# A change to a kernel

A Trainium2 kernel in Tile. Each change is traced through the code before it is run; then its result is given, and at the end why.

## The inputs

From the reference program:

~~~python
D_MODEL = 1024
BATCH = 1
SEQ = 1024
DEPTH = 2
DEC_BATCH = 8
DEC_SEQ = 16
PAST_LEN = 512
CHUNK = 64
HEAD_DIM = 64
Q_BLOCK = 128
H_A = 8
FORGET_BIAS_INIT = 3.0
H_B = 8
B_LEFT_CHUNKS = 8
B_REL_CLIP = 128
H_C = 16
HKV_C = 2
G_C = H_C // HKV_C
WINDOW = 128
C_LEFT_CHUNKS = WINDOW // CHUNK
T5_BUCKETS = 32
T5_MAX_DIST = 128
D_FF = -(-8 * D_MODEL // (3 * 256)) * 256
EPS = 1e-6
N_EVEN = (DEPTH + 1) // 2
N_ODD = DEPTH // 2
W_A = H_A * HEAD_DIM
W_B = H_B * HEAD_DIM
EVEN_IN = 3 * W_A + 3 * W_B + H_A
ODD_IN = (H_C + 2 * HKV_C) * HEAD_DIM
kernel_name = 'fox_chunkband_swa_sink_stream_step'
_drawn_inputs = setup_inputs
def setup_inputs(seed: int = 0) -> dict:
    key = jax.random.key(seed)
    ks = iter(jax.random.split(key, 32))
    def nrm(shape, scale=1.0):
        return jax.random.normal(next(ks), shape, jnp.float32) * scale
    lb = min(B_LEFT_CHUNKS * CHUNK, PAST_LEN)
    lc = min(C_LEFT_CHUNKS * CHUNK, PAST_LEN)
    return {
        'x_prompt': nrm((BATCH, SEQ, D_MODEL)),
        'x_sample': nrm((DEC_BATCH, DEC_SEQ, D_MODEL)),
        'cache_a_k': nrm((N_EVEN, DEC_BATCH, PAST_LEN, H_A, HEAD_DIM)),
        'cache_a_v': nrm((N_EVEN, DEC_BATCH, PAST_LEN, H_A, HEAD_DIM)),
        'cache_a_logf': jax.nn.log_sigmoid(FORGET_BIAS_INIT + nrm((N_EVEN, DEC_BATCH, PAST_LEN, H_A))),
        'cache_b_k': nrm((N_EVEN, DEC_BATCH, lb, H_B, HEAD_DIM)),
        'cache_b_v': nrm((N_EVEN, DEC_BATCH, lb, H_B, HEAD_DIM)),
        'cache_c_k': nrm((N_ODD, DEC_BATCH, lc, HKV_C, HEAD_DIM)),
        'cache_c_v': nrm((N_ODD, DEC_BATCH, lc, HKV_C, HEAD_DIM)),
        'norm_mix': 1.0 + nrm((DEPTH, D_MODEL), 0.05),
        'norm_ffn': 1.0 + nrm((DEPTH, D_MODEL), 0.05),
        'norm_final': 1.0 + nrm((D_MODEL,), 0.05),
        'w_in_even': nrm((N_EVEN, D_MODEL, EVEN_IN), D_MODEL ** -0.5),
        'b_forget': FORGET_BIAS_INIT + nrm((N_EVEN, H_A), 0.5),
        'rel_bias_b': nrm((N_EVEN, 2 * B_REL_CLIP + 1, H_B), 0.1),
        'w_out_even': nrm((N_EVEN, W_A + W_B, D_MODEL), (W_A + W_B) ** -0.5),
        'w_in_odd': nrm((N_ODD, D_MODEL, ODD_IN), D_MODEL ** -0.5),
        'sinks_c': nrm((N_ODD, H_C), 0.5),
        'w_out_odd': nrm((N_ODD, H_C * HEAD_DIM, D_MODEL), (H_C * HEAD_DIM) ** -0.5),
        't5_bias': nrm((T5_BUCKETS, H_C), 0.1),
        'w_ffn_in': nrm((DEPTH, D_MODEL, 2 * D_FF), D_MODEL ** -0.5),
        'w_ffn_out': nrm((DEPTH, D_FF, D_MODEL), D_FF ** -0.5),
    }
def setup_inputs(seed=0):
    import zlib
    import numpy as np
    out = dict(_drawn_inputs(seed))
    spreads = {}
    factors = {'rel_bias_b': 7.75, 'sinks_c': 8.0, 't5_bias': 5.037}
    for name, (base, spread) in spreads.items():
        noise = np.random.default_rng([zlib.crc32(name.encode()), seed]).standard_normal(out[name].shape)
        drawn = base * np.exp(spread * noise) if base else spread * noise
        out[name] = __import__('jax').numpy.asarray(drawn.astype(out[name].dtype))
    for name, factor in factors.items():
        out[name] = (out[name] * factor).astype(out[name].dtype)
    return out
~~~

## The kernel

This version passes the check below. Parts that the changes do not touch are left out, as marked.

~~~python
from contextlib import ExitStack
import numpy as np
import concourse.bacc as bacc
import concourse.bass as bass
import concourse.tile as tile
from concourse import bass_utils, mybir
from concourse._compat import with_exitstack
from concourse.masks import make_identity
F32 = mybir.dt.float32
F32R = mybir.dt.float32r
BF16 = mybir.dt.bfloat16
AF = mybir.ActivationFunctionType
ALU = mybir.AluOpType
PSUM = bass.MemoryType.PSUM
DRAM = bass.MemoryType.DRAM
P = 128
D = 1024
KT = D // P
NP = 1024
NS = 128
T = NP + NS
CHUNKS = [(0, 256), (256, 640), (640, T)]
HALF = T // 2
QW = HALF // 2
HD = 64
FF = 2816
NF = FF // P
PAST = 512
# ... lines 29 to 34 stand in the diff
PLAIN = (0, 10)
GROUPS = ((1, 2, 3), (4, 5, 6), (7, 8, 9))
DOWN = ("b11", "t1", "t2", "t3", "t4", "b21", "b22")
ORDER = DOWN
def split(total):
    if total <= 512:
        return [(0, total)]
    a = (total // 2 + P - 1) // P * P
    return [(0, a), (a, total)]
@with_exitstack
def model(ctx: ExitStack, tc: tile.TileContext, I, O):
    nc = tc.nc
    V, A, G, S, E = nc.vector, nc.scalar, nc.gpsimd, nc.sync, nc.tensor
    cons = ctx.enter_context(tc.tile_pool(name="cons", bufs=1))
    dr = ctx.enter_context(tc.tile_pool(name="dr", bufs=1, space=DRAM))
    def sb(name, side="left"):
        return tc.tile_pool(name=name, bufs=1, side=side, reuse_waits="tile")
    BANKS = {"s": 3, "t": 2, "o": 1, "m": 2}
    pp = ctx.enter_context(tc.tile_pool(name="pp", bufs=1, space=PSUM, reuse_waits="tile"))
    wp = ctx.enter_context(sb("w"))
# ... lines 55 to 58 left out
    mraw = wp.tile([P, 4 * VW], F32, name="mraw", tag="wr", bufs=3)[:, :P + 16]
# ... lines 60 to 64 left out
    eps = cons.tile([P, 1], F32, name="eps")
    V.memset(eps, 1e-6)
    spare = cons.tile([P, 1], F32, name="spare")
    gains = cons.tile([P, 5, KT], F32, name="gains")
# ... lines 69 to 93 left out
    od = [dr.tile([KT, P, T], F32, name=f"od_{i}") for i in range(2)]
    xd = dr.tile([2, P, KT, HALF], F32, name="xd")
    hd = dr.tile([4, P, T], F32, name="hd")
    hds = dr.tile([NF // 2, 7, P, HALF], F32, name="hds")
    uid = [0]
    def nm(s):
        uid[0] += 1
        return f"{s}_{uid[0]}"
# ... lines 102 to 105 left out
    def raw_weights(src):
        n = int(np.prod(src.shape[1:]))
        raw = wp.tile([P, 4 * VW], F32, name=nm("wr"), tag="wr", bufs=3)
        S.dma_start(raw[:, :n], src)
        return raw[:, :n]
    def parts(raw, other=None, eng=G):
        op, bufs = other or (wp, 3)
        hl = op.tile([P, 2, D if other else 4 * VW], F32R, name=nm("wh"), tag="wh", bufs=bufs)
        n = raw.shape[1]
        split2(hl[:, 0, :n], hl[:, 1, :n], raw, eng)
        return hl[:, 0, :n], hl[:, 1, :n]
    def weights(src, shape, other=None, eng=G):
        f = lambda t: t.rearrange("p (a b) -> p a b", b=shape[1])
        return tuple(f(t) for t in parts(raw_weights(src), other, eng))
    def passes(out, wts, acts, first=True, last=True, seen=False):
        n = len(wts)
        for i, ((wh_, wl_), (xh_, xl_)) in enumerate(zip(wts, acts)):
            E.matmul(out, wh_, xh_, start=first and i == 0, stop=False, skip_group_check=seen)
            E.matmul(out, wh_, xl_, start=False, stop=False, skip_group_check=seen)
            E.matmul(out, wl_, xh_, start=False, stop=last and i == n - 1, skip_group_check=seen)
    def add_square(pool, st, k, src):
        w = src.shape[-1]
        if k == 0:
            st["w"] = w
            st["acc"] = sq = pool.tile([P, w], F32, name=nm("acc"), tag="acc", bufs=2)
        else:
            st["sq"] = sq = pool.tile([P, w], F32, name=nm("sq"), tag="ta", bufs=3)
        A.activation(sq, src, AF.Square)
        if 0 < k < KT - 1:
            G.tensor_tensor(st["acc"], st["acc"], sq, ALU.add)
    def add_up(st):
        st["o"] = o = ps("o")[:, :st["w"]]
        E.matmul(o, ones, st["acc"], start=True, stop=False)
        E.matmul(o, ones, st["sq"], start=False, stop=True)
    def norm_rstd(pool, st):
        w, o = st["w"], st["o"]
        tl = lambda n, tag="tb", bufs=3: pool.tile([P, w], F32, name=nm(n), tag=tag, bufs=bufs)
        rt, ms, r0 = tl("rt"), tl("ms"), tl("r0")
        A.activation(rt, o, AF.Sqrt, bias=eps, scale=1.0 / D)
        V.tensor_scalar(ms, o, 1.0 / D, eps, ALU.mult, ALU.add)
        V.reciprocal(r0, rt)
        V.tensor_tensor(ms, ms, r0, ALU.mult)
        V.scalar_tensor_tensor(ms, ms, -0.5, r0, ALU.mult, ALU.mult)
        st["rs"] = rs = tl("rs", "rs", 1)
        V.scalar_tensor_tensor(rs, ms, 1.5, r0, ALU.add, ALU.mult)
    def scaled(out, src, k, gi, rs):
        V.scalar_tensor_tensor(out, src, gains[:, gi, k:k + 1], rs, ALU.mult, ALU.mult)
    def split2(hi, lo, src, eng):
        A.copy(hi, src)
        eng.tensor_tensor(lo, src, hi, ALU.subtract)
    def norm_step(pool, gi, x, k, st, act):
        hf = pool.tile([P, st["w"]], F32, name=nm("hf"), tag="ta", bufs=3)
        scaled(hf, x(k), k, gi, st["rs"])
        split2(act[0][:, k], act[1][:, k], hf, G if k % 4 else V)
    def norm_steps(pool, gi, x, st, act):
        return [(400, lambda: add_up(st)), (3200, lambda: norm_rstd(pool, st))] + [
            (800, lambda k=k: norm_step(pool, gi, x, k, st, act)) for k in range(KT)]
    def act_chunk(big, c0, c1):
        return tuple(big.tile([P, KT, c1 - c0], F32R, name=nm("h" + p), tag=f"h{p}{c0}") for p in "hl") + (c0, c1)
    def table(func):
        A.activation(spare, eps, func)
    rot = [0]
    def ps_any():
        rot[0] += 1
        return ps("msts"[rot[0] % 4])
    def chunk_steps(src, act, get, finish, pieces):
        st = {}
        def part(ci, g):
            hh, hl, c0, c1 = act[ci]
            if not st:
                st["w"] = weights(src, (KT, P))
            wh_, wl_ = st["w"]
            if g == 0:
                st["o", ci] = get()
            per = KT // pieces
            ks = range(g * per, g * per + per)
            passes(st["o", ci][:, :c1 - c0], [(wh_[:, k, :], wl_[:, k, :]) for k in ks],
                   [(hh[:, k], hl[:, k]) for k in ks], g == 0, g == pieces - 1)
            if g == pieces - 1:
                finish(st.pop(("o", ci)), c0, c1)
        return [[((c[3] - c[2]) * 10 // pieces, lambda ci=ci, g=g: part(ci, g)) for g in range(pieces)]
                for ci, c in enumerate(act)]
    def proj_q(src, act, pool, dst_heads, dst_sample, get=ps_any, pieces=1):
        def finish(o, c0, c1):
# ... lines 190 to 192 left out
            A.activation(qh_[:, :w], o[:, :w], AF.Copy, scale=-SCALE)
            V.scalar_tensor_tensor(ql_[:, :w], o[:, :w], -SCALE, qh_[:, :w], ALU.mult, ALU.subtract)
# ... lines 195 to 197 left out
            if c1 > NP:
                qf = pool.tile([P, NS], F32, name=nm("qf"), tag="qf", bufs=1)
                A.activation(qf, o[:, w:w + NS], AF.Copy, scale=-SCALE)
                S.dma_start(dst_sample, qf)
        return chunk_steps(src, act, get, finish, pieces)
    def proj_qc(j, act, pool, tiles):
        def finish(o, c0, c1):
# ... lines 205 to 207 left out
            for r in range(2):
                a, b = slice(r * HD, (r + 1) * HD), slice((1 - r) * HD, (2 - r) * HD)
                hi = tiles[j][a, r, c0:c0 + w]
                A.activation(hi, o[a, :w], AF.Copy, scale=-SCALE)
                V.scalar_tensor_tensor(tiles[j][b, r, c0:c0 + w], o[a, :w], -SCALE, hi, ALU.mult, ALU.subtract)
            if c1 > NP:
                qf = pool.tile([P, NS], F32, name=nm("qf"), tag="qf", bufs=1)
                A.activation(qf, o[:, w:w + NS], AF.Copy, scale=-SCALE)
                S.dma_start(qsm["c"][2 * j:2 * j + 2], qf)
        return [s_ for l in chunk_steps(I["w_qc"][j], act, lambda: ps("m"), finish, 4) for s_ in l]
    def proj_k(src, act, pool, out, dst_hi, dst_lo, dst_sample):
        def finish(o, c0, c1):
            w = min(c1, NP) - c0
            kf = pool.tile([P, c1 - c0], F32, name=nm("kf"), tag="kf", bufs=2)
            A.copy(kf, o[:, :c1 - c0])
# ... lines 223 to 225 left out
            A.copy(kh_[:, :w], o[:, :w])
            V.tensor_tensor(kl_[:, :w], o[:, :w], kh_[:, :w], ALU.subtract)
# ... lines 228 to 232 left out
    def proj_v(srcs, width, act, pool, nh, dst_out, dst_hl, dst_sample, gate=None):
        per = 4 if len(srcs) == 2 else 8
        ws = [weights(s, (per, width)) for s in srcs]
        wts = [(w[0][:, k, :], w[1][:, k, :]) for w in ws for k in range(per)]
        nv = nh * HD
        for tt in range(T // P):
            t0 = tt * P
            o = ps_any()
            hh, hl, c0, c1 = next(a for a in act if a[2] <= t0 < a[3])
            o0 = t0 - c0
            for k in range(KT):
                xh_, xl_ = hh[:, k, o0:o0 + P], hl[:, k, o0:o0 + P]
                E.matmul(o[:, :width], xh_, wts[k][0], start=k == 0, stop=False)
                E.matmul(o[:, :width], xh_, wts[k][1], start=False, stop=False)
                E.matmul(o[:, :width], xl_, wts[k][0], start=False, stop=k == KT - 1)
            vf = pool.tile([P, 256], F32, name=nm("vf"), tag="vf", bufs=2)
            A.copy(vf[:, :nv], o[:, :nv])
            S.dma_start(dst_out[t0:t0 + P], vf[:, :nv])
            if gate is not None:
                V.tensor_tensor(gate[:, tt * 8:(tt + 1) * 8], o[:, 256:264], bfg, ALU.add)
            if tt < NP // P:
                vt = pool.tile([P, 4, P], F32R, name=nm("vt"), tag="vt", bufs=2)
                ov = o[:, :nv].rearrange("p (h d) -> p h d", d=HD)
                A.copy(vt[:, :nh, 0:HD], ov)
                V.tensor_tensor(vt[:, :nh, HD:P], ov, vt[:, :nh, 0:HD], ALU.subtract)
# ... lines 258 to 260 left out
    def proj_vt(src, act, pool, out, dst_hl, dst_sample):
        full = pool.tile([P, T], F32, name="vtf")
        done = [0]
        def finish(o, c0, c1):
            A.copy(full[:, c0:c1], o[:, :c1 - c0])
            S.dma_start(out[:, c0:c1], full[:, c0:c1])
            pt = ps_any()
            while (done[0] + 1) * P <= c1:
                tt = done[0]
                done[0] += 1
                c = slice(tt % 4 * P, (tt % 4 + 1) * P)
                E.transpose(pt[:, c], full[:, tt * P:(tt + 1) * P], ident)
                if tt < NP // P:
                    vt = pool.tile([P, 2, P], F32R, name=nm("vt"), tag="vt", bufs=2)
                    ov = pt[:, c].rearrange("p (h d) -> p h d", d=HD)
                    A.copy(vt[:, :, 0:HD], ov)
                    V.tensor_tensor(vt[:, :, HD:P], ov, vt[:, :, 0:HD], ALU.subtract)
                    S.dma_start(dst_hl[:, tt], f32(vt))
                else:
                    vn = pool.tile([P, P], F32, name=nm("vn"), tag="vn", bufs=1)
                    A.copy(vn, pt[:, c])
                    S.dma_start(dst_sample, vn)
        return chunk_steps(src, act, ps_any, finish, 1)
    def softmax(pool, t, segs, n, mins, on_act):
        for i, (sp, c0, c1, bias) in enumerate(segs):
            init = mins[:, i - 1:i] if i else BIG
            V.tensor_tensor_reduce(t[:, c0:c1], sp, bias, 1.0, init, ALU.add, ALU.min, mins[:, i:i + 1])
# ... lines 288 to 313 left out
    def score_step(pool, kind, h, tq, un):
# ... lines 315 to 317 left out
        if kind == "a":
            bias = pool.tile([P, NP], F32, name=nm("bq"), tag="bq", bufs=2)
            G.tensor_tensor(bias[:, :n], bt[:, :n], cqp[:, tq, h:h + 1].to_broadcast([P, n]),
                            ALU.subtract)
        else:
            bias = bt[:, 640 - n:640]
# ... lines 324 to 339 left out
    def transpose_step(pool, i, j, un):
        te, to = 2 * i, 2 * i + 1
        pt = ps("t")
# ... lines 343 to 345 left out
        for jj in range(2):
            kb = un["b0"] + j + jj
            for s_, tq in ((0, to), (1, te)):
                kb0, tl = un[tq]
# ... lines 350 to 392 left out
    def run(steps):
        for _, f in steps:
            f()
    def prompt_steps(pool, late, kinds="ab"):
# ... lines 397 to 417 left out
        seq, n = [], 0
        for ts, _ in ap:
# ... lines 420 to 430 left out
    def sample_steps(pool, qbd, nbs):
        st = {}
# ... lines 433 to 437 left out
        def load(kind, b, un):
# ... lines 439 to 450 left out
            if kind == "a":
                un["bias"] = bias = pool.tile([P, SK], F32, name=nm("sbi"), tag="sbi", bufs=1)
# ... lines 453 to 474 left out
        def trans(un):
            un["p"] = pts = pool.tile([P, 5, P], F32, name=nm("spt"), tag="spt", bufs=1)
            pt = ps("t")
# ... lines 478 to 480 left out
            pt = ps("m")
# ... lines 482 to 543 left out
    def c_transpose(pool, t_, un):
        nb = 1 if t_ == 0 else 2
        w = nb * 256
        pt = ps("t")
# ... lines 548 to 554 left out
        V.tensor_tensor(pl[:, :w], pt[:, :w], ph[:, :w], ALU.subtract)
    pair = {}
    def c_values(pool, j, t_, un):
# ... lines 558 to 568 left out
        A.copy(tmp, op[HD:P, :256])
        split_r = lambda z: z.rearrange("p (r t) -> p r t", r=2)
        V.tensor_tensor(ob[:, :, t_ % 2 * P:(t_ % 2 + 1) * P], split_r(op[0:HD, :256]), split_r(tmp), ALU.add)
# ... lines 572 to 574 left out
    def c_steps(pool, qt):
        sc, ap = [], []
        ld = {}
        def load(j):
# ... lines 579 to 590 left out
            G.tensor_scalar(bt, bt, -1.0, 1.0, ALU.mult, ALU.mult)
# ... lines 592 to 612 left out
    def c_sample_steps(pool):
        def ld(shape, src, name):
            t = pool.tile(shape, F32, name=name)
            S.dma_start(t, src)
            return t
        st = {}
        def head():
# ... lines 620 to 623 left out
            G.tensor_scalar(bs, bs, -1.0, 1.0, ALU.mult, ALU.mult)
# ... lines 625 to 627 left out
        def load(b, un):
            cols = slice(b * 16, (b + 1) * 16)
# ... lines 630 to 636 left out
        def scores(b, kv, un):
            rows = slice(kv * HD, (kv + 1) * HD)
            qb = pool.tile([P, P], F32, name=nm("qb"), tag="qb", bufs=2)
            G.tensor_copy(qb[rows].rearrange("p (g t) -> p g t", t=16),
# ... lines 641 to 643 left out
            un["t", kv] = c_soft(pool, sp[:, :CK], st["b"][:, kv], CK, st["s"][:, kv:kv + 1], A, 4)
        def values(b, kv, un):
            rows = slice(kv * HD, (kv + 1) * HD)
            t = un["t", kv]
            pt = ps("t")
            E.transpose(pt[:, :P], t[:, :P], ident)
            E.transpose(pt[:16, P:2 * P], t[:, P:CK], ident)
            pts = pool.tile([P, 2, P], F32, name=nm("pts"), tag="pts", bufs=2)
            A.copy(pts[:, 0], pt[:, :P])
            A.copy(pts[:16, 1], pt[:16, P:2 * P])
# ... lines 654 to 656 left out
            A.copy(st["o"][rows, :, b * 16:(b + 1) * 16], op[rows, :P].rearrange("p (g t) -> p g t", t=16))
# ... lines 658 to 672 left out
    def xq(q, k):
        return X[q // 2][k // 2][:, k % 2, q % 2 * QW:(q % 2 + 1) * QW]
    def x_tile(h, i, shape=(2, HALF), dt=F32):
        return xp[h].tile([P, *shape], dt, name=nm(f"x{h}"), tag=f"x{h}{i}", bufs=1)
    def x_load(src):
        def step(h, i):
            X[h][i] = x_tile(h, i)
            S.dma_start(X[h][i], src(h, i))
        return [(1, lambda h=h, i=i: step(h, i)) for h in range(2) for i in range(4)]
    def page(n, shape=(4, QW), dt=F32R):
        return pages[(n >= 8) + (n >= 12) + (n >= 18)].tile([P, *shape], dt, name=nm("pg"), tag=f"g{n}", bufs=1)
    def out_load(pool, o_scr, q, at):
        hl = [[page(at + 2 * p + i) for i in range(2)] for p in range(2)]
        def step(k):
            raw = pool.tile([P, 2, QW], F32, name=nm("oraw"), tag="pp", bufs=2)
            S.dma_start(raw, o_scr[k:k + 2, :, q * QW:(q + 1) * QW].rearrange("k p t -> p k t"))
# ... lines 689 to 731 stand in the diff
            self.pairs = [(f, g) for f in range(0, NF, 2) for g in range(2)]
            self.sts, self.nx, self.kept = {}, 0, {}
        def bank(self, n):
            if n == "x":
                self.nx += 1
                return ps("ssso"[self.nx % 4])
            return ps({"f": "m", "y": "t"}[n])
        def load(self, i):
            f, g = self.pairs[i]
            st = self.sts[i] = {}
            src = I["w_ffn_in"][self.layer]
            st["raw"] = ra, _ = [raw_weights(src[f + j, g]) for j in range(2)]
            hi, lo = parts(ra, None, V if i == 0 else V if i == 1 else G)
            st["a11"], st["a12"] = (hi, lo, 0), (hi, lo, 512)
        def sums(self, i, part):
            st = self.sts[i]
            ra, rb = st["raw"]
            a11, a12, a21, a22 = ra[:, :512], ra[:, 512:], rb[:, :512], rb[:, 512:]
            if part == 0:
                st["sa"] = sa = x_tile(1, 0, (D,))
                V.tensor_tensor(sa[:, :512], a21, a22, ALU.add)
                V.tensor_tensor(sa[:, 512:], sa[:, :512], a11, ALU.subtract)
                hi, lo = parts(sa, None, V if i == 0 else G)
                st["s1"], st["s2"] = (hi, lo, 0), (hi, lo, 512)
                return
            t = x_tile(1, 1, (2, 512), F32R)
            split2(t[:, 0], t[:, 1], a22, G)
            st["a22"] = (t[:, 0], t[:, 1], 0)
            V.tensor_tensor(a12, a12, st["sa"][:, 512:], ALU.subtract)
            V.tensor_tensor(a11, a11, a21, ALU.subtract)
            hi, lo = parts(ra)
            st["s3"], st["s4"] = (hi, lo, 0), (hi, lo, 512)
            del st["raw"], st["sa"]
        def product(self, i, an, bn, bank, first):
            st = self.sts[i]
            hi, lo, k0 = st[an]
            for q in range(2):
                if first:
                    st[bank, q] = self.bank(bank)
                bh, bl = self.b[bn, q]
                cs = [slice(k0 + k * P, k0 + (k + 1) * P) for k in range(4)]
                passes(st[bank, q][:, :QW], [(hi[:, c], lo[:, c]) for c in cs],
                       [(bh[:, k], bl[:, k]) for k in range(4)], first, True, True)
        def keep(self, i, n, fn):
            f, g = self.pairs[i]
            fo, half = {"c11": (0, 0), "c12": (0, 1), "c21": (1, 0), "c22": (1, 1)}[n]
            for q in range(2):
                if not g:
                    place, at = {"c11": (2, 0), "c12": (2, 2), "c22": (3, 0), "c21": (3, 2)}[n]
                    early = i == 0 and n == "c11"
                    if q == 0 and not early and (at == 0 or i == 0 and place == 2):
                        self.kept[place] = x_tile(1, place, (4, QW))
                    if early:
                        t = self.pool.tile([P, QW], F32, name=nm("sg"), tag="ta", bufs=3)
                    else:
                        t = self.kept[place][:, at + q]
                    self.sts[i][n, q] = t
                    A.activation(t, fn(q, t), AF.Silu)
                elif f // 2 in PLAIN:
                    t = self.pool.tile([P, QW], F32, name=nm("hd"), tag="ta", bufs=3)
                    V.tensor_tensor(t, fn(q, t), self.sts[i - 1][n, q], ALU.mult)
                    c0 = half * HALF + q * QW
                    A.dma_start(hd[2 * PLAIN.index(f // 2) + fo, :, c0:c0 + QW], t)
                else:
                    tag, bufs = {"c11": ("acc", 2), "c22": ("tb", 3), "c21": ("rs", 1) if q else ("tb", 3),
                                 "c12": ("ta", 3)}[n]
                    t = self.pool.tile([P, QW], F32, name=nm("hd"), tag=tag, bufs=bufs)
                    V.tensor_tensor(t, fn(q, t), self.sts[i - 1][n, q], ALU.mult)
                    self.hidden(i, n, q, t)
        def hidden(self, i, n, q, t):
            hs = self.sts[i]
            def store(name, t):
                S.dma_start(hds[self.pairs[i][0] // 2, DOWN.index(name), :, q * QW:(q + 1) * QW], t)
            if n != "c12":
                hs["h" + n, q] = t
                store("b" + n[1:], t)
                return
            c11, c21, c22 = (hs.pop(("h" + z, q)) for z in ("c11", "c21", "c22"))
            V.tensor_tensor(c11, t, c11, ALU.subtract)
            G.tensor_tensor(t, c22, t, ALU.subtract)
            V.tensor_tensor(c22, c22, c11, ALU.subtract)
            G.tensor_tensor(c21, c21, c22, ALU.subtract)
            for name, z in (("t1", c11), ("t3", t), ("t2", c22), ("t4", c21)):
                store(name, z)
        def front(self, i):
            st = self.sts[i]
            def one():
                self.product(i, "a11", "b11", "f", True)
                p1 = self.pool.tile([P, 2, QW], F32, name=nm("p1"), tag="pp", bufs=2)
                for q in range(2):
                    st["p1", q] = p1[:, q]
                    A.copy(st["p1", q], st["f", q][:, :QW])
            def two():
                self.product(i, "a12", "b21", "f", False)
                self.keep(i, "c11", lambda q, t: st["f", q][:, :QW])
            return [(2940, one), (2940, two)]
        def back(self, i):
            st = self.sts[i]
            def plus(n):
                for q in range(2):
                    st[n, q] = self.pool.tile([P, QW], F32, name=nm(n), tag="tw", bufs=4)
                    V.tensor_tensor(st[n, q], st["p1", q], st["x", q][:, :QW], ALU.add)
            def added(a, bank):
                def fn(q, t):
                    V.tensor_tensor(t, st[a, q], st[bank, q][:, :QW], ALU.add)
                    return t
                return fn
            def one():
                self.product(i, "s2", "t2", "x", True)
                plus("u2")
                self.product(i, "s1", "t1", "y", True)
            def two():
                self.product(i, "s3", "t3", "x", False)
                plus("u3")
                self.keep(i, "c22", added("u3", "y"))
            def three():
                self.product(i, "a22", "t4", "x", False)
                self.keep(i, "c21", added("p1", "x"))
                self.product(i, "s4", "b22", "y", False)
                self.keep(i, "c12", added("u2", "y"))
                if self.pairs[i][1]:
                    self.sts.pop(i - 1)
                    self.sts.pop(i)
            return [(5880, one), (2940, two), (5880, three)]
        def rest(self):
            n = len(self.pairs)
            for i in range(n):
                if i > 1:
                    run(self.front(i))
                if i + 2 < n:
                    self.load(i + 2)
                back = self.back(i)
                run(back[:2])
                if i == 0:
                    self.sums(1, 0)
                run(back[2:])
                if i == 0:
                    self.sums(1, 1)
                if i + 2 < n:
                    for part in range(2):
                        self.sums(i + 2, part)
    def down(layer, name, last):
        wb = ExitStack()
        pb = wb.enter_context(sb(name + "wb"))
# ... lines 876 to 882 stand in the diff
        def prep(f, ops, eng):
            w = weights(src[2 * PLAIN[f // 2] + f % 2], (KT, P), None, eng)
            raw = staged(hd[f], (T,))
            hi, lo = (page(f % 2 + n, (T,)) for n in (0, 2))
            split2(hi, lo, raw, eng)
            ops.append((w, (hi, lo)))
        def step(ops, q, j, hook=None):
            o = ps_any()
            c0 = q * QW
            passes(o[:, :QW], [(w[0][:, j, :], w[1][:, j, :]) for w, _ in ops],
                   [(h[0][:, c0:c0 + QW], h[1][:, c0:c0 + QW]) for _, h in ops])
            V.tensor_tensor(xq(q, j), xq(q, j), o[:, :QW], ALU.add)
            if hook is not None:
                hook(q, j)
        us = [page(4 + q, (4, QW), F32) for q in range(2)]
        def group_load(st, r):
            for k, p in enumerate(st["pairs"]):
                st["w", r, k] = t = pb.tile([P, D], F32, name=nm("wd"), tag="wd", bufs=9)
                S.dma_start(t, src[2 * p + r])
        def prep_a(st, n, k):
            f, f1 = st["w", 0, k], st["w", 1, k]
            a11, a12, a21, a22 = f[:, :512], f1[:, :512], f[:, 512:], f1[:, 512:]
            if n == "t1":
                st["s", k] = pb.tile([P, 512], F32, name=nm("sd"), tag="sd", bufs=3)
            z = st.get(("s", k))
            if n == "t1":
                G.tensor_tensor(z, a21, a22, ALU.add)
            elif n == "t2":
                V.tensor_tensor(z, z, a11, ALU.subtract)
            elif n == "t3":
                G.tensor_tensor(a11, a11, a21, ALU.subtract)
            elif n == "b22":
                V.tensor_tensor(z, a12, z, ALU.subtract)
            raw = {"b11": a11, "t3": a11, "t4": a22, "b21": a12}.get(n, z)
            i = ap[0] % 3
            if i == 0:
                ap[1:] = [wp.tile([P, 2, 4 * VW], F32R, name=nm("wh"), tag="wh", bufs=3)]
            if i < 2:
                hi, lo = (ap[1][:, z, 512 * i:512 * (i + 1)] for z in range(2))
            else:
                t = wp.tile([P, 4 * VW], F32R, name=nm("wr"), tag="wr", bufs=3)
                hi, lo = t[:, :512], t[:, 512:1024]
            ap[0] += 1
            split2(hi, lo, raw, G if n != "b22" else V)
# ... lines 927 to 933 stand in the diff
        def product(st, n, j, q):
            o = ps_any()[:, :QW]
            c = slice(q * QW, (q + 1) * QW)
            ks = range(len(st["pairs"]))
            passes(o, [tuple(z[:, j * P:(j + 1) * P] for z in st[n, "a", k]) for k in ks],
                   [(st[n, "b", k][:, 0, c], st[n, "b", k][:, 1, c]) for k in ks])
            u = us[q][:, j]
            x11, x12, x21, x22 = xq(q, j), xq(2 + q, j), xq(q, j + 4), xq(2 + q, j + 4)
            for z in {"b11": (x11, u), "t1": (x12, x22), "t2": (u,), "t3": (x21, x22), "t4": (x21,),
                      "b21": (x11,), "b22": (x12,)}[n]:
                if n == "b11" and z is u and st["first"]:
                    A.copy(u, o)
                else:
                    V.tensor_tensor(z, z, o, ALU.add)
        def combine(j, q):
            for z in (xq(2 + q, j), xq(q, j + 4), xq(2 + q, j + 4)):
                G.tensor_tensor(z, z, us[q][:, j], ALU.add)
        firsts, finals = [], []
        run([(1, lambda f=f: prep(f, firsts, G)) for f in range(2)])
        run(x_load(lambda h, i: xd[h, :, 2 * i:2 * i + 2]))
        work, preps = [], []
        for i, g in enumerate(GROUPS):
# ... lines 956 to 967 left out
                work.append(w)
        preps.append([(1, lambda f=f: prep(f, finals, V)) for f in (2, 3)])
        run(merge([(1, lambda q=q, j=j: step(firsts, q, j)) for q in range(4) for j in range(KT)], preps[0]))
        for w, l in zip(work, preps[1:]):
            run(merge(w, l))
        wb.close()
        pgs[2].close()
        pgs[1].close()
        last(lambda q, hook: [(1100, lambda j=j: step(finals, q, j, hook)) for j in range(KT)])
        pgs[0].close()
    def block_tail(li, o_scr, w_src, last, beside=None):
        gi = 2 * li + 1
        name = f"f{li}"
        pgs[:] = [ExitStack() for _ in range(4)]
        tmp, ws = ExitStack(), ExitStack()
        pages[:] = [pgs[i].enter_context(sb(f"{name}g{i}", "right")) for i in range(2)]
# ... lines 984 to 990 stand in the diff
        def store(h, i0, i1):
            for i in range(i0, i1):
# ... lines 993 to 1009 stand in the diff
            run(merge(steps[0], load(1) + load(2), other[:len(other) // 2]))
            run(steps[1][:1])
# ... lines 1012 to 1037 stand in the diff
        gu.sums(0, 1)
        gu.rest()
        tmp.close()
        pgs[3].close()
        table(AF.Sqrt)
        down(li, name, last)
    def last_block(steps, pool, gi, then, after):
        sums = [{} for _ in range(4)]
        hook = lambda q, j: add_square(pool, sums[q], j, xq(q, j))
        todo = []
        for q in range(4):
            run(merge(steps(q, hook), todo))
            todo = then(q, sums[q])
        after(todo)
    in0 = ExitStack()
    big = in0.enter_context(sb("big0"))
    act = [act_chunk(big, *c) for c in CHUNKS]
    pq = ExitStack()
    pin = pq.enter_context(sb("pina", "right"))
# ... lines 1057 to 1065 left out
    def in_proj(ki, pool, units):
        kind = "ab"[ki]
        for p in units:
            if p < 8:
                run(flat(unit(ki, p, pool)))
# ... lines 1071 to 1074 left out
            proj_v(src, VW if first else 256, act, pool, 4, O[f"{kind}_v"][:, u * 256:(u + 1) * 256],
# ... lines 1076 to 1078 left out
    with sb("px0", "right") as px:
        table(AF.Sqrt)
        first = [unit(0, p, pin) for p in range(3)]
        for ci, (c0, c1) in enumerate(CHUNKS):
            xc = px.tile([P, KT, c1 - c0], F32, name=nm("xc"), tag=f"xc{ci}", bufs=1)
            step = 1 if ci == 0 else 2
            for k in range(0, KT, step):
                S.dma_start(xc[:, k:k + step], I["x"][:, k:k + step, c0:c1])
            st = {}
            def square(k, xc=xc, st=st, ci=ci):
                w = xc.shape[2]
# ... lines 1090 to 1092 left out
                A.activation(sq, xc[:, k], AF.Square)
                E.matmul(st["o"], ones, sq, start=k == 0, stop=k == KT - 1)
            todo = [(1, lambda k=k: square(k)) for k in range(KT)]
            todo += norm_steps(px, 0, lambda k, xc=xc: xc[:, k], st, act[ci])[1:]
            run(merge(flat(f[ci - 1] for f in first) if ci else [], todo))
        run(flat(f[-1] for f in first))
# ... lines 1099 to 1103 left out
    pa = pat.enter_context(sb("patin", "right"))
    late = {}
    pr = prompt_steps(pa, late)
    with sb("pinb", "right") as pin:
        in_proj(1, pin, (0, 1, 8, 2, 3, 9, 4, 5, 6))
        run(pr[0])
# ... lines 1110 to 1113 left out
    for h in (1, 0):
        xp[h] = xst.enter_context(sb(f"x{h}"))
    X = [[None] * 4 for _ in range(2)]
    pages, pgs = [], []
    late["p"] = pat.enter_context(sb("patout", "right"))
    with sb("samp", "right") as pa:
        nbs = pa.tile([P, SK], F32, name="nbs")
        S.dma_start(nbs, I["bias_bs"])
        G.tensor_scalar(nbs, nbs, -1.0, 1.0, ALU.mult, ALU.mult)
        qbd = [pa.tile([P, 640], F32, name=f"qbd{i}") for i in range(2)]
        for z in qbd:
            G.memset(z, 0.0)
        run(pr[1])
        ld = x_load(lambda h, i: I["x"][:, 2 * i:2 * i + 2, h * HALF:(h + 1) * HALF])
        run(merge(flat(pr[2:]), sample_steps(pa, qbd, nbs), ld))
# ... lines 1129 to 1131 left out
    def last0(steps):
        big = l1.enter_context(sb("big1"))
        act.extend(act_chunk(big, q * QW, (q + 1) * QW) for q in range(4))
        with sb("pn1", "right") as pn:
            last_block(steps, pn, 2, lambda q, st: norm_steps(pn, 2, lambda k: xq(q, k), st, act[q]), run)
    block_tail(0, od[0], I["w_out"][0], last0)
    with sb("pin1", "right") as pin:
        first = [proj_k(I["w_kc"], act, pin, O["c_kt"], kh["c"], kl["c"], ksm["c"]),
                 proj_vt(I["w_vc"], act, pin, O["c_vt"], vs["c"], vsm["c"])]
        run(flat(f[ci] for ci in range(4) for f in first))
    with sb("pat1", "right") as pa:
# ... lines 1143 to 1145 left out
        run(qst[0])
        run(qst[1])
        cut = len(cst) * 13 // 16
        run(merge(flat(cst[:cut]), flat(qst[2:])))
        run(flat(cst[cut:]))
    l1.close()
    def last1(steps):
        with sb("pfin", "right") as pf:
            def out(q, k, st):
                y = pf.tile([P, 2, QW], F32, name=nm("y"), tag="y", bufs=4)
                for i in range(2):
                    scaled(y[:, i], xq(q, k + i), k + i, 4, st["rs"])
                S.dma_start(O["y"][k:k + 2, :, q * QW:(q + 1) * QW].rearrange("k p t -> p k t"), y)
            def then(q, st):
                return [(400, lambda: add_up(st)), (3200, lambda: norm_rstd(pf, st))] + [
                    (1600, lambda k=k: out(q, k, st)) for k in range(0, KT, 2)]
            last_block(steps, pf, 4, then, run)
    block_tail(1, od[1], I["w_out"][1], last1, c_sample_steps)
    xst.close()
def forget(nc, pool, nm, ps, z, ident, ones, I, O, cpd, lsd, csd, cqp, cqs):
    V, A, S, E = nc.vector, nc.scalar, nc.sync, nc.tensor
    tl = lambda s: pool.tile([P, 72], F32, name=s)
    nz, na, e, w, lw, rw, lf = (tl(s) for s in ("nz", "na", "ez", "wz", "lw", "rw", "lf"))
    V.tensor_scalar(nz, z, -1.0, None, ALU.mult)
    V.tensor_tensor(na, z, nz, ALU.min)
    A.activation(e, na, AF.Exp)
    V.tensor_scalar(w, e, 1.0, None, ALU.add)
    A.activation(lw, w, AF.Ln)
# ... lines 1174 to 1182 left out
    for a, b in ((0, 4), (4, 8), (8, 9)):
        pt = ps("t")
# ... lines 1185 to 1191 left out
    pt = ps("t")
# ... lines 1193 to 1210 left out
def layout(inp):
# ... lines 1212 to 1262 left out
    tb, tcb = f("rel_bias_b")[0], f("t5_bias")
# ... lines 1264 to 1275 left out
    I = {k: nc.dram_tensor(k, v.shape, F32, kind="ExternalInput").ap() for k, v in arrays.items()}
# ... lines 1277 to 1291 left out
~~~

## The check

Each version is built for the chip and then run in the instruction-level simulator with its race detector on. The run must end, and the outputs must be finite and agree with the reference within bounds. A version can fail by a data race, a semaphore race, a deadlock, NaN or inf, wrong values, a read of memory that it has not written, or a refusal by the build. The simulator fills memory that was never written with NaN and refuses most reads of bytes that still belong to an earlier tile. Tile gives a tile its slot at its first write; tiles of one tag take their slots in the order in which the code first writes them, while other ready work may be reordered; a deadlock over slots is found when the kernel is built. The race detector takes semaphore waits and drains, with what follows from them, as order. Queue order serves between TensorE's matmuls and transposes, except in the row-tile case below; on another engine it does not order a compute instruction's write after an earlier compute instruction's read, whatever the distance. It also counts as data races, when nothing orders them, two engines on one PSUM bank and 32-partition quadrant, reads included; two matmuls from different row tiles of one tiling mode into one bank and quadrant; and two Pool instructions in which different Q7 cores both read or both write the same 16 partitions, the cores being counted from each operand's start partition. A wait on an engine's compute instruction covers its earlier compute instructions. Most reads of SBUF or PSUM bytes last written under another tensor's name are refused, padding included.

## Change 1, to the kernel above

~~~diff
--- before.py
+++ after.py
@@ -29,6 +29,8 @@
 SK = PAST + 16
 CK = 128 + 16
 VW = 264
+KEEP = 4
+QS = (0, 2, 1, 3)
 BIG = 1e30
 SCALE = 0.125
 TS = ("t2", "t1", "t3", "t4", "b22")
@@ -689,43 +691,53 @@
             split2(*(hl[p][k // 4][:, k % 4:k % 4 + 2] for p in range(2)), raw, V)
         return [(1, lambda k=k: step(k)) for k in range(0, KT, 2)], hl
     def out_proj(w_src, acts, pool, wpool, sums):
-        todo = [(q, j) for q in range(4) for j in range(KT) if q == 0 or j > 3]
-        ws = {}
-        def step(q, j):
-            while todo and (todo[0][0] < q or todo[0][0] == q and todo[0][1] <= j + 2 or j > 3 and todo[0] <= (q + 1, j - 3)):
-                q_, j_ = todo.pop(0)
-                ws[j_] = weights(w_src[j_], (KT, P), (wpool, 4) if j_ < 4 else None, G if q_ == 3 and j_ % 2 else V)
-            wh_, wl_ = ws[j]
-            hi, lo = acts[q]
+        seq = list(range(KT))
+        ring = seq[KEEP:]
+        for q in range(3):
+            ring = ring[1:] + ring[:1]
+            seq += ring[:3] + list(range(KEEP)) + ring[3:]
+        have, todo = {}, [(n, seq[n]) for n in range(KT)] + [(KT * q + 3, seq[KT * q + 7]) for q in range(1, 4)]
+        def step(n):
+            i, j = n // KT, seq[n]
+            q = QS[i]
+            while todo and todo[0][0] <= n + (2 if n < KT else 0):
+                j_ = todo.pop(0)[1]
+                have[j_] = weights(w_src[j_], (KT, P), (wpool, KEEP) if j_ < KEEP else None, V)
+            wh_, wl_ = have[j]
+            hi, lo = acts[i]
             o = ps_any()
             passes(o[:, :QW], [(wh_[:, k, :], wl_[:, k, :]) for k in range(KT)],
                    [(hi[k // 4][:, k % 4], lo[k // 4][:, k % 4]) for k in range(KT)])
             V.tensor_tensor(xq(q, j), xq(q, j), o[:, :QW], ALU.add)
-            add_square(pool, sums[q], j, xq(q, j))
-        return [[(2940, lambda q=q, j=j: step(q, j)) for j in range(KT)] for q in range(4)]
+            add_square(pool, sums[q], n % KT, xq(q, j))
+        return [[(2940, lambda n=n: step(n)) for n in range(KT * q, KT * q + KT)] for q in range(4)]
     def b_first(pool, gi, st, b, q, k):
         for n, kk in (("b11", k), ("b21", k + 4)):
             hf = pool.tile([P, QW], F32, name=nm("hf"), tag="tw", bufs=4)
             scaled(hf, xq(q, kk), kk, gi, st["rs"])
             split2(b[n, q][0][:, k], b[n, q][1][:, k], hf, G if kk % 2 else V)
-    def b_second(pool, gi, st, b, q, k):
-        h12, h22, t1, t2 = (pool.tile([P, QW], F32, name=nm(n), tag="tw", bufs=4) for n in ("h12", "h22", "t1", "t2"))
+    def b_second(pool, gi, st, b, q, k, names):
+        h12, h22 = (pool.tile([P, QW], F32, name=nm(n), tag="tw", bufs=4) for n in ("h12", "h22"))
         part = lambda n: (b[n, q][0][:, k], b[n, q][1][:, k])
         scaled(h12, xq(2 + q, k), k, gi, st["rs"])
         scaled(h22, xq(2 + q, k + 4), k + 4, gi, st["rs"])
-        hi, lo = part("b11")
-        V.tensor_tensor(t1, h12, hi, ALU.subtract)
-        V.tensor_tensor(t1, t1, lo, ALU.subtract)
-        V.tensor_tensor(t2, h22, t1, ALU.subtract)
-        split2(*part("t2"), t2, G)
-        split2(*part("t1"), t1, V)
-        G.tensor_tensor(h12, h22, h12, ALU.subtract)
-        split2(*part("t3"), h12, V if k % 2 else G)
-        split2(*part("b22"), h22, V)
-        hi, lo = part("b21")
-        G.tensor_tensor(t2, hi, t2, ALU.subtract)
-        V.tensor_tensor(t2, t2, lo, ALU.add)
-        split2(*part("t4"), t2, G)
+        if "t1" in names:
+            t1, t2 = (pool.tile([P, QW], F32, name=nm(n), tag="tw", bufs=4) for n in ("t1", "t2"))
+            hi, lo = part("b11")
+            V.tensor_tensor(t1, h12, hi, ALU.subtract)
+            V.tensor_tensor(t1, t1, lo, ALU.subtract)
+            V.tensor_tensor(t2, h22, t1, ALU.subtract)
+            split2(*part("t2"), t2, G)
+            split2(*part("t1"), t1, V)
+        if "t3" in names:
+            G.tensor_tensor(h12, h22, h12, ALU.subtract)
+            split2(*part("t3"), h12, V if k % 2 else G)
+            split2(*part("b22"), h22, V)
+        if "t4" in names:
+            hi, lo = part("b21")
+            G.tensor_tensor(t2, hi, t2, ALU.subtract)
+            V.tensor_tensor(t2, t2, lo, ALU.add)
+            split2(*part("t4"), t2, G)
     class GateUp:
         def __init__(self, layer, b, pool):
             self.layer, self.b, self.pool = layer, b, pool
@@ -876,7 +888,7 @@
         src = I["w_ffn_out"][layer]
         hrs, bp, ap = [0], [0], [0]
         def staged(src, shape):
-            t = page((6, 7, 16, 17)[hrs[0] % 4], shape, F32)
+            t = page(8 + hrs[0] % 4, shape, F32)
             hrs[0] += 1
             S.dma_start(t, src)
             return t
@@ -927,7 +939,7 @@
             st[n, "a", k] = hi, lo
         def prep_b(st, n, k):
             raw = staged(hds[st["pairs"][k], DOWN.index(n)], (HALF,))
-            t = page(8 + bp[0] % 8, (2, HALF))
+            t = page((6, 7, 12, 13, 14, 15, 16, 17)[bp[0] % 8], (2, HALF))
             bp[0] += 1
             split2(t[:, 0], t[:, 1], raw, V)
             st[n, "b", k] = t
@@ -984,7 +996,7 @@
         pt = tmp.enter_context(sb(name + "t"))
         b, sums, acts, loads = {}, [{} for _ in range(4)], [], []
         def load(q):
-            l, a = out_load(pt, o_scr, q, 4 * q)
+            l, a = out_load(pt, o_scr, QS[q], 4 * q)
             acts.append(a)
             return l
         steps = out_proj(w_src, acts, pt, ws.enter_context(sb(name + "w")), sums)
@@ -993,17 +1005,18 @@
                 S.dma_start(xd[h, :, 2 * i:2 * i + 2], X[h][i])
         def first_norm(q):
             for i, n in enumerate(("b11", "b21")):
-                b[n, q] = page(4 * q + 2 * i), page(4 * q + 2 * i + 1)
+                b[n, q] = page(8 * q + 2 * i), page(8 * q + 2 * i + 1)
             norm_rstd(pt, sums[q])
             for k in range(4):
                 b_first(pt, gi, sums[q], b, q, k)
-        def second_norm(q, free):
-            for n in TS:
-                b[n, q] = [page(z) if z >= 0 else x_tile(0, z + 4, (4, QW), F32R) for z in (free.pop(0) for _ in range(2))]
+        def second_norm(q, places, names=TS):
+            for n in names:
+                b[n, q] = [page(z) if z >= 0 else x_tile(0, z + 4, (4, QW), F32R) for z in places[n]]
             st = sums[2 + q]
-            norm_rstd(pt, st)
+            if "rs" not in st:
+                norm_rstd(pt, st)
             for k in range(4):
-                b_second(pt, gi, st, b, q, k)
+                b_second(pt, gi, st, b, q, k, names)
         run(load(0))
         with sb(name + "s", "right") as pool:
             other = beside(pool) if beside else []
@@ -1012,26 +1025,27 @@
             add_up(sums[0])
             run(merge(steps[1][1:], other[len(other) // 2:]))
             first_norm(0)
-        store(0, 0, 2)
         pages.append(pgs[2].enter_context(sb(name + "g2", "right")))
         run(steps[2][:1])
-        add_up(sums[1])
+        add_up(sums[2])
         run(merge(steps[2][1:], load(3)))
-        first_norm(1)
-        store(0, 2, 4)
+        second_norm(0, {"t2": (4, 5), "t1": (6, 7), "t4": (16, 17)}, ("t1", "t2", "t4"))
+        store(0, 0, 4)
         gu = GateUp(li, b, pt)
         run(steps[3][:1])
-        add_up(sums[2])
+        add_up(sums[1])
         run(steps[3][1:])
-        add_up(sums[3])
-        second_norm(0, [-4, -3, -2, -1, 8, 9, 10, 11, 16, 17])
+        first_norm(1)
+        second_norm(0, {"t3": (-4, -3), "b22": (-2, -1)}, ("t3", "b22"))
         gu.load(0)
         gu.load(1)
         ws.close()
         pages.append(pgs[3].enter_context(sb(name + "g3", "right")))
         store(1, 0, 2)
-        run(gu.front(0))
-        second_norm(1, [12, 13, 14, 15, 18, 19, 20, 21, 22, 23])
+        run(gu.front(0)[:1])
+        add_up(sums[3])
+        run(gu.front(0)[1:])
+        second_norm(1, {n: (12 + i + 2 * (i > 3), 13 + i + 2 * (i > 3)) for i, n in zip(range(0, 10, 2), TS)})
         store(1, 2, 4)
         gu.sums(0, 0)
         run(gu.front(1))
~~~

### Trace

1. The hunks, in order.
   - Constants `KEEP = 4`, `QS = (0, 2, 1, 3)`.
   - `out_proj`: a flat sequence of 32 steps over tags `wh` (wp, 3 slots) and `wh` (wpool, 4 slots), with `sums[q]` indexed through `QS`.
   - `b_second`: takes `names`, so one call may build only some operands; tag `tw`, 4 slots.
   - `staged` and `prep_b` in `down`: page numbers 8..11, and 6, 7, 12..17.
   - `load`: takes column quarter `QS[q]`.
   - `first_norm`: pages 8q onward. `second_norm`: explicit places, and `norm_rstd` is skipped when `"rs" in st`.
   - `block_tail`: new order of `add_up`, norms, stores and the first `front`; tags `rs`, `acc`, `ta`, `tb`, `tw`, PSUM bank `o`.

2. Weight ring. With ring = [4,5,6,7], `seq` is 0..7, then 5,6,7,0,1,2,3,4, then 6,7,4,0,1,2,3,5, then 7,4,5,0,1,2,3,6. `todo` holds (0,0)..(7,7), (11,4), (19,5), (27,6). Is a weight read after its slot is retaken?
   - n = 5 loads 7 into the slot of 4, last read at n = 4. Slots then hold 5, 6, 7.
   - Steps 8, 9, 10 read 5, 6, 7. n = 11 loads 4 over 5, which step 8 read last; step 15 reads 4.
   - Steps 16 to 18 read 6, 7, 4. n = 19 loads 5 over 6; step 23 reads it.
   - Steps 24 to 26 read 7, 4, 5. n = 27 loads 6 over 7; step 31 reads it.
   Tiles 0..3 keep their four wpool slots. Every reload follows the last reader in code order, so the ring closes.

3. Quarters. `load(q)` reads columns `QS[q]`, and `step` takes `acts[i]` and `xq(QS[i], j)`; both use the same map. Pass 1 is quarter 2, pass 2 is quarter 1. `add_square` gets `n % KT`, 0..7 in every pass, so `acc` starts at 0 and `st["sq"]` is the eighth square, whatever column tile it came from. The sum over eight tiles does not depend on order.

4. `acc`, 2 slots: sums[0], sums[2], sums[1], sums[3]. `run(steps[2][:1])` makes sums[1]'s acc after `add_up(sums[0])`; `run(steps[3][:1])` makes sums[3]'s after `add_up(sums[2])`. Both close. The `sq` of sums[3], tag `ta`, must last to `add_up(sums[3])`, which now follows `gu.front(0)[:1]`. Between them `first_norm` and `second_norm` take `tb`, `rs`, `tw`, and `one()` takes `pp`. The early `ta` tile of `keep` comes in `two()`, after the add. That closes.

5. Pages. Acts occupy 0-3, 4-7, 8-11, 12-15. `first_norm(0)` takes 0-3 after pass 0. The first `second_norm(0, ...)` takes 4-7 after pass 1, and 16, 17 from the third pool, already appended. `first_norm(1)` takes 8-11 after pass 2. `second_norm(1, ...)` expands to t2 (12,13), t1 (14,15), t3 (18,19), t4 (20,21), b22 (22,23), skipping 16, 17; the fourth pool is open by then. Places -4..-1 are `x_tile(0, 0..3)`: X[0] is stored by `store(0, 0, 4)` and last read by `first_norm(1)`, both earlier in code. In `down`, pages 6, 7 and 8..17 all lie in pools still open. The largest page shapes are 4·288 = 2·576 = 1152 words, the same bytes. No conflict.

6. `b_second` split. The first call has ("t1", "t2", "t4"): t2 is made in the "t1" branch, and the "t4" branch reads it in the same call. The second call has ("t3", "b22"): only h12 and h22 are needed, recomputed from `xq(2, ...)`. X[1] quarter 2 is not changed in between, since pass 3 touches quarter 3. Values would agree, provided `st["rs"]` is still available.

7. That proviso is the question. `norm_rstd` creates `rs` by `tl("rs", "rs", 1)`: one slot of tag `rs` in `pt`, for every caller in `block_tail`. The code order in `block_tail` is now:
   - `second_norm(0, {...}, ("t1", "t2", "t4"))`: `norm_rstd(pt, sums[2])` makes the quarter-2 `rs`, here R2.
   - `first_norm(1)`: `norm_rstd(pt, sums[1])` makes R1, the same tag.
   - `second_norm(0, {...}, ("t3", "b22"))`: `"rs" in st` holds, so `scaled(h12, xq(2 + q, k), ..., st["rs"])` reads R2 again.
   R2 therefore has readers that stand in the code after R1's first write, and there is one slot.

8. Can R1 get its slot? A tile is released only when all its accessors have run. R2's accessors include the late `scaled` into h12 and h22, so R1's first write waits for these.

9. Could those late reads be moved ahead of R1? They write h12 and h22, fresh tiles of tag `tw`, 4 slots. In code, `first_norm(1)` creates eight `hf` tiles of the same tag first (two per k, four k), each first written by `scaled(hf, ..., st["rs"])` with R1. Tiles of one tag are first written in code order, so the late h12 cannot be written before those hf tiles. The loop is: R1's write needs R2 released; R2's release needs the late h12; the late h12 comes after the hf writes; the hf writes need R1. Nothing outside breaks it. The one-slot count is printed, and so is the pool `pt` in each call.

10. Does the earlier code have the same cycle? There, one call of `second_norm` used its `rs` entirely before the next `norm_rstd`, so each R was finished before the next was written. Here `first_norm(0)` still completes sums[0]'s `rs` before sums[2]'s. Only the split pair around `first_norm(1)` crosses it.

11. PSUM, briefly. `add_up(sums[2])` and its `norm_rstd` both precede `add_up(sums[1])`, so bank `o` is read before reuse. `add_up(sums[3])` follows `one()` of front(0), which uses the banks of "m". All closes.

12. Weighing. Weights, quarters, squares, pages and banks hold. The `rs` slot forms a closed wait that no schedule avoids, in the first `block_tail`, and a slot cycle is found when the kernel is built, ahead of any race or value. The forecast is a deadlock over the single `rs` slot.

Verdict before the run: it deadlocks (chance of passing: 4 in 100).

### Result

The version deadlocked.

~~~text
DeadlockException: Deadlock detected!
Tile x1_2083_10234 (needed by I-10235, InstTensorCopy from kernel.py::156) is waiting for a slot of tag 'x11' of pool 'x1' (bufs=1); all of that tag's slots are held by x1_1423_7071.
Tile x1_2076_10169 (needed by I-10170, InstTensorTensor from kernel.py::764) is waiting for a slot of tag 'x10' of pool 'x1' (bufs=1); all of that tag's slots are held by x1_1243_6406.
Tile wr_2038_9988 (needed by I-9989, InstDMACopy from kernel.py::111) is waiting for a slot of tag 'wr' of pool 'w' (bufs=3); all of that tag's slots are held by wr_2034_9979, wr_2035_9981, wr_2037_9986.
Tile rs_2013_9905 (needed by I-9906, InstTensorScalarPtr from kernel.py::152) is waiting for a slot of tag 'rs' of pool 'f0t' (bufs=1); all of that tag's slots are held by rs_1970_9581.
Tile ms_2057_10070 (needed by I-10073, InstTensorScalarPtr from kernel.py::147) is waiting for a slot of tag 'tb' of pool 'f0t' (bufs=3); all of that tag's slots are held by ms_2011_9898, r0_2012_9899, rt_2056_10069.
If the tiles on a line above must be live at the same time, raise bufs= for their tag or give some of them another tag.
  line 1292, in kernel: with tile.TileContext(nc) as tc:
~~~

## Trying a fix

Steps 7 to 9 found this fault: `rs_2013` (I-9906) waits for the one `rs` slot of `f0t`, held by `rs_1970`, quarter 2's. The repair must hold that tile elsewhere across `first_norm(1)`; tag `pp` has two slots, both idle between `load(3)` and `front(0)`.

~~~diff
--- before.py
+++ after.py
@@ -140,5 +140,5 @@
         E.matmul(o, ones, st["acc"], start=True, stop=False)
         E.matmul(o, ones, st["sq"], start=False, stop=True)
-    def norm_rstd(pool, st):
+    def norm_rstd(pool, st, tag="rs", bufs=1):
         w, o = st["w"], st["o"]
         tl = lambda n, tag="tb", bufs=3: pool.tile([P, w], F32, name=nm(n), tag=tag, bufs=bufs)
@@ -149,5 +149,5 @@
         V.tensor_tensor(ms, ms, r0, ALU.mult)
         V.scalar_tensor_tensor(ms, ms, -0.5, r0, ALU.mult, ALU.mult)
-        st["rs"] = rs = tl("rs", "rs", 1)
+        st["rs"] = rs = tl("rs", tag, bufs)
         V.scalar_tensor_tensor(rs, ms, 1.5, r0, ALU.add, ALU.mult)
     def scaled(out, src, k, gi, rs):
@@ -1015,5 +1015,5 @@
             st = sums[2 + q]
             if "rs" not in st:
-                norm_rstd(pt, st)
+                norm_rstd(pt, st, *(("rs", 1) if q else ("pp", 2)))
             for k in range(4):
                 b_second(pt, gi, st, b, q, k, names)
~~~

Quarter 1's `rs` now waits only for quarter 0's, whose readers are finished. The quarter-2 tile follows the last `oraw` in tag `pp`; `front(0)` takes the other slot and `front(1)` comes after the late reads, so two slots suffice. Its 288 words fit the 576 of the tag, so no space is added. The remaining risk is a second fault in the new page and ring order that the build stopped short of showing. Chance of passing: 85 in 100.

The patched version passed the check.

The pass confirms that moving quarter 2's `rs` to tag `pp` cures the fault, with the split of `second_norm` kept whole and in both blocks. It gives up a little slack: that write now waits for an `oraw` slot, and one `p1` tile waits for the late `scaled` reads, which precede it in the code. Another tag was not the only way to hold the tile: a second slot of tag `rs` would break the same loop, though the pass does not show whether it would fit. The patched version was not run on a chip.

## Why change 1 failed

The rule that decides the case comes from Tile: a tile gives up its slot only after all its accessors, and tiles of one tag are first written in code order. A late reader whose own output is a fresh tile of some tag therefore cannot be moved ahead of that tag's earlier tiles. Here those are the `hf` tiles of `first_norm(1)`, which need quarter 1's `rs`, and that tile waits for the slot that the late reader still holds.

In the kernel before the change, one `second_norm` call finished with its `rs` before the next `norm_rstd`, so one slot was enough.

On a chip. The build stops while the instructions are being ordered, so no program exists and nothing reaches a chip.

The trace in hindsight. Steps 7 to 9 decided it, and they hold: one `rs` slot, a late reader of the earlier tile, and the `tw` order that keeps that reader in place. The pool `f0t` in the message confirms step 12's placing in the first `block_tail`. Steps 2 to 6 and 11, on the ring, quarters, squares, pages and banks, could not be tested by the stopped build. The patched version leaves those parts as they were and passes, which bears out their conclusion that no second fault lay there. The remark in step 3 that the sum does not depend on order is true only apart from fp32 rounding; the pass shows that the difference stays within the bounds.

To carry over. When a step is split and keeps a cached tile for its second half, check whether another tile of the same tag is first written between the halves, count the slots, and see whether tag order or a dependency stops the late readers from moving ahead.
